# A change to a kernel

A Trainium2 kernel in raw Bass. Each change is traced through the code before it is run; then its result is given, and at the end why.

## The inputs

From the reference program:

~~~python
D_MODEL = 2048
BATCH = 1
SEQ = 256
DEPTH = 1
HEAD_DIM = 128
N_HEADS_DIFF = 6
N_HEADS_MOBA = 4
N_HEADS_DIL = 6
N_SELF_HEADS = N_HEADS_DIFF + N_HEADS_MOBA + N_HEADS_DIL
W_DIFF = N_HEADS_DIFF * HEAD_DIM
W_MOBA = N_HEADS_MOBA * HEAD_DIM
W_DIL = N_HEADS_DIL * HEAD_DIM
MIX_WIDTH = W_DIFF + W_MOBA + W_DIL
DIFF_QK_DIM = HEAD_DIM // 2
Q_BLOCK = 128
MOBA_BLOCK = 256
MOBA_TOPK = 3
MOBA_Q_CHUNK = 64
DIL_PAIRS = ((128, 1), (512, 4), (2048, 16))
DIL_BLOCK = 128
N_BUCKETS = 32
REL_MAX_DIST = 2048
N_MEM = 256
N_MEM_HEADS = 4
MEM_WIDTH = N_MEM_HEADS * HEAD_DIM
D_FF = 5632
CONV_WIDTH = 3
NORM_EPS = 1e-6
NEG_INF = -1e30
MIX_WIDTH_2 = D_MODEL
NSA_HEADS = 8
NSA_KV_HEADS = 2
HEAD_DIM_2 = MIX_WIDTH_2 // 2 // NSA_HEADS
NSA_WIDTH = NSA_HEADS * HEAD_DIM_2
GQA_GROUP = NSA_HEADS // NSA_KV_HEADS
KV_WIDTH = NSA_KV_HEADS * HEAD_DIM_2
ROPE_DIM = HEAD_DIM_2 // 4
ROPE_THETA = 500000.0
CMP_LEN = 32
CMP_STRIDE = 16
CMP_HIDDEN = 2 * HEAD_DIM_2
SEL_LEN = 64
def setup_inputs(seed=0):
    out = dict(first_inputs(seed))
    for name, value in second_inputs(seed + 1).items():
        if name != "x":
            out[name + "_2"] = value
    return out
def setup_inputs(seed=0):
    import zlib
    import numpy as np
    out = dict(_drawn_inputs(seed))
    spreads = {}
    factors = {'g_mix': 2.874,
     'diff_subln': 4.049,
     'g_cross': 8.0,
     'g_mem': 8.0,
     'g_ffn': 3.803,
     'conv_b': 8.0,
     'ff1_pre_g_2': 4.503,
     'ff1_post_g_2': 6.37,
     'mix_pre_g_2': 3.498,
     'mix_post_g_2': 13.6,
     'cmp_pos_k_2': 8.0,
     'nsa_gate_b_2': 50.085,
     'conv_b_2': 3.144,
     'rg_b_a_2': 54.164,
     'rg_b_i_2': 40.398,
     'attn_out_g_2': 27.918,
     'rec_out_g_2': 27.885,
     'ff2_pre_g_2': 22.925,
     'ff2_post_g_2': 37.391,
     'ple_pre_g_2': 34.612,
     'ple_post_g_2': 25.516,
     'cmp_pos_v_2': 6.571}
    for name, (base, spread) in spreads.items():
        noise = np.random.default_rng([zlib.crc32(name.encode()), seed]).standard_normal(out[name].shape)
        drawn = base * np.exp(spread * noise) if base else spread * noise
        out[name] = __import__('jax').numpy.asarray(drawn.astype(out[name].dtype))
    for name, factor in factors.items():
        out[name] = (out[name] * factor).astype(out[name].dtype)
    return out
~~~

## The kernel

This version passes the check below. Parts that the changes do not touch are left out, as marked.

~~~python
import math
from contextlib import ExitStack
import numpy as np
import concourse.bass as bass
from concourse import mybir
F32 = mybir.dt.float32
F32R = mybir.dt.float32r
I32 = mybir.dt.int32
ALU = mybir.AluOpType
ACT = mybir.ActivationFunctionType
AX_X = mybir.AxisListType.X
P = 128
T = 256
D = 2048
DC = D // P
FF = 5632
FC = FF // P
NB = 512
# ... lines 19 to 22 left out
SCALE = 128 ** -0.5
DIFF_SCALE = 64 ** -0.5
# ... lines 25 to 32 left out
VEC_AT = {}
# ... lines 34 to 55 left out
HEADS = [0, 1, 2, 3, 4, 5, 10, 11, 12, 13, 14, 15, 6, 7, 8, 9]
START = [1, 5, 9, 13, 17, 21, 41, 43, 46, 48, 51, 53, 57, 59, 62, 64]
LAG = [3 if h < 6 else 2 for h in HEADS]
OUT_AT = [h if h < 6 else ([42, 43, 6, 7][h - 6] if h < 10 else 36 + h - 10) for h in range(16)]
# ... lines 60 to 116 left out
    add = np.tile(np.where(dist >= 0, 0.0, NEG), (16, 1))
# ... lines 118 to 123 left out
        self.eng, self.sem, self.n, self.reg = eng, sem, 0, 0
# ... lines 125 to 133 left out
        self.first, self.per, self.reg = self.n, per, i * per
# ... lines 135 to 137 left out
def run_blocks(eng, ph, block, chain=None, per=0, peel=0):
# ... lines 139 to 153 left out
def program(nc, a, out):
    with ExitStack() as ctx:
        base = 16512
        at = {}
# ... lines 158 to 171 left out
        X = sb("X", "x", [P, DC, T])
        OPR = sb("OPR", "op", [P, DC, 2, T], F32R)
        OPF = sb("OPF", "op", [P, 8192])
        HR = sb("HR", "h", [P, FC, 2, T], F32R)
        HF = sb("HF", "h", [P, FC * 512])
        HFc = HF[:, :].rearrange("p (c t) -> p c t", t=T)
        vec = sb("vec", "vec", [P, NVEC])
        T1 = sb("T1", "t1", [P, 4, T])
        T2 = sb("T2", "t2", [P, 4, T])
        S = sb("S", "s", [P, 2688])
        RSTD = sb("RSTD", "rstd", [P, T])
        RSTDM = sb("RSTDM", "rstd_mem", [P, T])
        ident = sb("ident", "ident", [P, P])
        ones = sb("ones", "ones", [P, P])
        SM = sb("SM", "sm", [P, 64])
        acc = ctx.enter_context(nc.psum_tensor("acc", [P, 8, 512], F32))
        rtab_dram = nc.dram_tensor("rtab", [16, 512], F32)
        def sem(name):
            return ctx.enter_context(nc.semaphore(name))
# ... lines 191 to 198 left out
        tab_loaded, lam_loaded, mem_loaded = sem("tab_loaded"), sem("lam_loaded"), sem("mem_loaded")
        ssq_src, ssq_done, gp_chain = sem("ssq_src"), sem("ssq_done"), sem("gp_chain")
# ... lines 201 to 206 stand in the diff
        half_c = sem("half_c")
        half_mm = sem("half_mm")
        half_t1, half_y, post_sq, first_x = sem("half_t1"), sem("half_y"), sem("post_sq"), sem("first_x")
# ... lines 210 to 240 left out
        r_ps, sp_e, sp_es, r_ix, r_la, r_a, r_w, r_sw, r_gel, r_out = (
            sem("r_ps"), sem("sp_e"), sem("sp_es"), sem("r_ix"), sem("r_la"), sem("r_a"), sem("r_w"), sem("r_sw"), sem("r_gel"),
# ... lines 243 to 248 stand in the diff
        def t1_count(g):
            return g + 1 - (0 if g < 3 else 13 if g < 18 else 14 if g < 76 else 31)
# ... lines 251 to 256 left out
        def block_of(ph, c):
            return dict(u0=ph["u0"] + c * ph["upc"], upc=ph["upc"])
        def last_quarter(name):
            Y = OPF[:, 4096:8192].rearrange("p (c t) -> p c t", t=T)
            return {"final": (X[:, 12:16, :], ssq_src, SRC["final"] + 4),
                    "ff1_post": (Y[:, 12:16, :], acc_free, PH["in_c"]["c0"]),
                    "mix_post": (HFc[:, 12:16, :], wo_done, 4),
                    "ff2_post": (Y[:, 12:16, :], acc_free, PH["ple_gate"]["c0"]),
                    "ple_post": (HFc[:, 32:36, :], y_done, 4)}[name]
        def last_of(ph):
# ... lines 267 to 272 stand in the diff
        P_RAW, P_OP = 2048, 5
        PF = OPF[:, P_RAW:P_RAW + 512].rearrange("p (c t) -> p c t", t=T)
        def v(name, c=0, n=1):
            s = VEC_AT[name] + c
            return vec[:, s:s + n]
        NORMS = ["mix", "mem", "cross", "ffn", "final", "ff1_pre", "ff1_post", "mix_pre",
                 "attn", "rec", "mix_post", "ff2_pre", "ff2_post", "ple_pre", "ple_post"]
        N = {n: i for i, n in enumerate(NORMS)}
        PRE = {n: i for i, n in enumerate(["mix", "cross", "ffn", "ff1_pre", "mix_pre", "ff2_pre", "ple_pre"])}
# ... lines 282 to 284 left out
        FIRST_X = {n: i for i, n in enumerate(["mix_pre", "ff2_pre", "ple_pre"])}
        GG = SM[:, 0:16]
# ... lines 287 to 292 stand in the diff
        n = 0
        for name, k in OPS:
# ... lines 295 to 315 left out
        NMX, SUM, RZ = 0, 16, 32
# ... lines 317 to 341 left out
        POSF, TURNS, RED = (HF[0:32, NP + T * k:NP + T * (k + 1)] for k in (1, 2, 3))
# ... lines 343 to 364 left out
        def _(sp):
# ... lines 366 to 426 left out
            for s, unit in enumerate(STAGE):
                if s < 8:
                    continue
                if unit[0] == "w":
                    _, _, col, u = unit
                    src = a["w_in_2"][256 * u:256 * u + 256, col:col + NB].rearrange("(k p) n -> p k n", p=P)
                elif unit[0] == "c":
                    src = a[("cmp_k_w1_2", "cmp_v_w1_2")[unit[1]]][512 * unit[2]:512 * unit[2] + 512, :]\
                        .rearrange("(l p) n -> p l n", p=P)
                elif unit[0] == "g":
                    src = a["w_in_2"][1024 * unit[1]:1024 * unit[1] + 1024, 2560:2560 + P].rearrange("(k p) n -> p k n", p=P)
                else:
                    src = a[("rg_w_a_2", "rg_w_i_2")[unit[1]]].rearrange("h i j -> i h j")
# ... lines 440 to 459 left out
        def _(pe):
            def stat(name, src, bank=7, wait=True):
                pe.wait_ge(colsum_ready, N[name] + 1)
                pe.wait_ge(ones_set, 3)
                pe.matmul(acc[:, bank, 0:T], ones[:, :], src, start=True, stop=True).then_inc(stat_ready, 1)
                if wait:
                    pe.wait_ge(var_ready, N[name] + 1)
            colsum = S[:, 1024:1280]
            def keep_busy(name, n):
                x = T1R[:, 0:2, :] if name == "mix_post" else OPR[:, 0, :, :] if name == "ple_post" else HR[:, 0, :, :]
                for _ in range(n):
                    pe.matmul(acc[:, post_bank(name) - 3, :], x[:, 0, 0:P], x, start=True, stop=True)
            def proj_part(c, k, some):
                s = (PH["ple_p"]["u0"] + c) % SLOTS
                x = OPR[:, P_OP + k, :, :]
                for t in some:
# ... lines 476 to 478 left out
                    pe.matmul(dst, w_hi, x[:, 0, :], start=k == 0 and t % 2 == 0, stop=False, skip_group_check=True)
# ... lines 480 to 505 stand in the diff
                    proj_part(1, 1, range(4)).then_inc(units_used, 1)
                    pe.wait_ge(acc_free, last_of(PH[UNDER[name]]) + 1)
                    pe.wait_ge(lo_done, PH["ple_p"]["u0"] + 3)
# ... lines 509 to 516 stand in the diff
                pe.wait_ge(ones_set, 3)
                pe.matmul(acc[:, stat_bank(ph), 0:T], ones[:, :], colsum, start=True, stop=True).then_inc(stat_ready, 1)
# ... lines 519 to 528 left out
            def gemm(name, opr, ready, tiles=4, norm=None, after=None, cross=False, half=None, post=False):
# ... lines 530 to 533 left out
                def block(c, i):
# ... lines 535 to 544 left out
                    for v in range(2 * ph["upc"] if paired else ph["upc"]):
# ... lines 546 to 552 left out
                        if behind_final:
                            pe.wait_ge(final_sum, 1)
                            pe.wait_ge(ones_set, 3)
                            pe.matmul(acc[:, b + 3, 0:T], ones[:, :], colsum, start=True, stop=True).then_inc(stat_ready, 1)
# ... lines 557 to 565 left out
                        def chunk(k, some):
                            x = opr(chunks * u + k)
                            last = u == ph["upc"] - 1 and k == chunks - 1
# ... lines 569 to 1008 left out
        def _(act):
# ... lines 1010 to 1025 left out
            def splits(ph, c, i, first=0, end=None):
                for u in range(first, ph["upc"] if end is None else end):
                    n = ph["u0"] + c * ph["upc"] + u + LEAD
                    if n < UNITS:
                        split(n, i, ph["upc"])
                    if ph["name"] == "down" and c >= 1 and 8 <= u < 12:
                        operand_hi(4 * (c - 1) + u - 8)
            def operand_hi(k):
                if k == 0:
                    act.wait_ge(gg_ready, 1)
                if k % 4 == 0:
                    act.wait_ge(ssq_src, SRC["final"] + k // 4 + 1)
                act.activation(OPR[:, k, 0, :], X[:, k, :], ACT.Copy, scale=GG[:, k:k + 1]).then_inc(xs_hi, 1)
            def take(ph, c, i, tiles=4, used=None):
                g = ph["c0"] + c
                if used is None:
                    act.wait_ge(units_used, i * (2 * ph["upc"]) + (ph["u0"] + (c + 1) * ph["upc"]))
# ... lines 1043 to 1047 left out
                act.activation(T1[:, 0:tiles, :], acc[:, b:b + tiles, T:2 * T], ACT.Copy).then_inc(t1_full, 1)
# ... lines 1049 to 1060 left out
            def take_halves(ph, name):
# ... lines 1062 to 1064 left out
                act.wait_ge(half_mm, POSTS[name] + 1)
                act.activation(T1[:, 0:2, :], acc[:, b:b + 2, T:2 * T], ACT.Copy).then_inc(half_t1, 1)
                act.wait_ge(units_used, ph["u0"] + ph["cbs"] * ph["upc"])
                act.activation(T1[:, 2:4, :], acc[:, b + 2:b + 4, T:2 * T], ACT.Copy).then_inc(t1_full, 1)
            def post_squares(name):
                src, done, count = last_quarter(name)
                act.wait_ge(colsum_ready, N[name] + 1)
                for h in range(2):
                    if h == 0:
# ... lines 1074 to 1079 stand in the diff
                ph = PH[name]
                def block(c, i):
# ... lines 1082 to 1087 left out
                        return
                    if name == "w_in" and c >= 3:
# ... lines 1090 to 1096 stand in the diff
                    if not first:
                        splits(ph, c, i, 1 if norm and isinstance(i, int) and c == (2 if name in PAIRED else 1) else 0)
                    take(ph, c, i, tiles)
                    if first:
                        split(ph["u0"] + ph["upc"] + LEAD, 0)
                        std(norm, bank=stat_bank(ph))
                    after(c, i)
                run_blocks(act, ph, block, peel=2 if post else 1 if norm else 0)
            def std(name, width=D, bank=7, factor=1.0):
                act.wait_ge(stat_ready, N[name] + 1)
# ... lines 1107 to 1112 stand in the diff
                act.activation(HFc[:, 20 + 4 * c:24 + 4 * c, :], acc[:, b:b + 2, :].rearrange("p b (x t) -> p (b x) t", t=T),
                               ACT.Copy).then_inc(p_out, 1)
            def prep(src, gain, dst, norm=None, ph=None, sq=None, start=0):
                paired = ph and ph["name"] in PREP_PAIRED
                for c in range(start, DC):
                    if norm == "ple_pre" and c == 2:
                        proj_copy(1)
                        split(ph["u0"] + 1, 0)
                    if norm == "ple_pre" and c == 4:
# ... lines 1122 to 1129 left out
                    elif norm in FIRST_X and c < 3:
                        act.wait_ge(first_x, 3 * FIRST_X[norm] + c + 1)
# ... lines 1132 to 1137 stand in the diff
                        if norm != "ple_pre" or c > 5:
                            split(ph["u0"] + c - 1, 0)
# ... lines 1140 to 1142 left out
                if ph and not paired:
                    for u in range(DC // 2 - 3, ph["upc"]):
                        split(ph["u0"] + LEAD + u, 0)
            def square(name, g):
                act.activation(sq_at(name, g), X[:, 4 * g:4 * g + 4, :].rearrange("p c t -> p (c t)"), ACT.Square)\
                   .then_inc(sq_done, 1)
            act.wait_ge(vec_loaded, 16)
            for u in range(DC // 2):
                if u % 2 == 0:
                    act.wait_ge(x_in[u // 2], 16)
                for c in (2 * u, 2 * u + 1):
                    act.activation(OPR[:, c, 0, :], X[:, c, :], ACT.Copy, scale=v("g_mix", c)).then_inc(xs_hi, 1)
# ... lines 1155 to 1161 left out
            act.activation(SM[:, LAMS + 2:LAMS + 4], SM[:, LAMS:LAMS + 2], ACT.Exp).then_inc(lam_exp, 1)
# ... lines 1163 to 1170 left out
            def q_rev(p):
# ... lines 1172 to 1180 left out
                act.activation(Qrev[p % 2], HFc[:, QC[h], ::-1], ACT.Copy,
                               scale=DIFF_SCALE if h < 6 else SCALE).then_inc(a_q, 1)
            def exps(m):
# ... lines 1184 to 1187 left out
                act.activation(P_sb[m % 2][:, 0:256], S_sb[m % 2][:, 0:256], ACT.Exp,
                               bias=SM[:, NMX + i:NMX + i + 1], accum_out=SM[:, SUM + i:SUM + i + 1])
                act.activation(P_sb[m % 2][:, 256:384], S_sb[m % 2][:, 256:384], ACT.Exp,
                               bias=SM[:, NMX + i + 1:NMX + i + 2],
# ... lines 1192 to 1197 left out
            def o_hi(p):
                act.wait_ge(a_o, p + 1)
                src = acc[:, 7, 0:T][:, ::-1]
# ... lines 1201 to 1295 left out
            def ff_up(name, f, conv, norm):
                ph = PH[name]
                def silu(j, i, gate, n, between):
                    act.wait_ge(g_pre, i + n)
                    if conv:
                        for t in range(4):
                            act.activation(SIL[:, t, :], gate[:, t, :], ACT.Identity,
                                           scale=vec[:, bass.ds(i * 4 + (VEC_AT["conv_w"] + 2 * FC + 4 * j + t), 1)],
                                           bias=vec[:, bass.ds(i * 4 + (VEC_AT["conv_b"] + 4 * j + t), 1)])\
# ... lines 1305 to 1310 left out
                def high(j, i, n):
                    act.wait_ge(u_mul, i + n)
                    act.activation(HR[:, bass.ds(i * 4 + 4 * j, 4), 0, :], T2[:, :, :], ACT.Copy).then_inc(hid_hi, 1)
# ... lines 1314 to 1345 left out
            for g in range(4):
                act.wait_ge(ssq_src, SRC["ff1_pre"] + g + 1)
                square("ff1_pre", g)
                split(u0 + 7 + 2 * g, 0)
                split(u0 + 8 + 2 * g, 0)
# ... lines 1351 to 1357 stand in the diff
            act.dma_start(POS[:, :], a["pos"].partition_broadcast(32)).then_inc(pos_loaded, 16)
            n0, g0 = PH["nsa"]["u0"] - 8, PH["nsa"]["c0"]
# ... lines 1360 to 1362 left out
            std("mix_pre", bank=3)
            split(n0 + 10, 0)
            split(n0 + 11, 0)
            def high_part(c):
                act.wait_ge(cb_f, 2 - c)
                act.activation(windows_at(c, 0), WIN.rearrange("p (l x) -> p l x", x=30), ACT.Copy).then_inc(cb_hi, 1)
# ... lines 1369 to 1371 left out
            def n_exp(h):
# ... lines 1373 to 1375 left out
                for i, (lo, hi) in enumerate(SEG):
                    e = act.activation(nsa_e[h % 2][:, lo:hi], nsa_s[h % 2][:, lo:hi], ACT.Exp,
                                       bias=SM[:, 8 * (h % 2) + i:8 * (h % 2) + i + 1],
                                       accum_out=SM[:, NSUM[h % 2] + i:NSUM[h % 2] + i + 1])
                e.then_inc(n_p, 1)
            def n_copy(h):
# ... lines 1382 to 1386 left out
                act.activation(ptt[:, :, :], acc[:, 4:6, 0:384], ACT.Copy).then_inc(n_pt, 1)
            def n_out(h):
                act.wait_ge(n_o, h + 1)
                act.activation(HFc[:, OF + h, :], acc[:, 6, 0:T], ACT.Copy).then_inc(n_of, 1)
# ... lines 1391 to 1394 left out
            def head_squares(first, h):
                dst = T2 if h else S[:, 0:1024].rearrange("p (c t) -> p c t", t=T)
                act.activation(dst[:, :, :], HFc[:, first + 4 * h:first + 4 * h + 4, :], ACT.Square).then_inc(head_sq, 1)
# ... lines 1398 to 1401 left out
            for s in range(8, 84):
# ... lines 1403 to 1427 left out
                if s == 49:
                    act.wait_ge(gb_loaded, 16)
                    act.wait_ge(acc_free, g0 + 5)
                    act.activation(HFc[0:24, ZG, :], HFc[0:24, ZG, :], ACT.Sigmoid,
                                   bias=SM[0:24, 56:57]).then_inc(gt_sig, 1)
# ... lines 1433 to 1438 left out
                if s in CONV0:
                    act.wait_ge(acc_free, g0 + (6 if s < 60 else 7))
                    for k in CONV0[s]:
                        act.activation(XC[:, k, :], HFc[:, ZX + k, :], ACT.Identity,
                                       scale=v("conv_w_2", 24 + k), bias=v("conv_b_2", k)).then_inc(r_c0, 1)
# ... lines 1444 to 1459 left out
            def rec_hi(c):
                act.activation(OPR[:, c, 0, :], XC[:, c, :], ACT.Copy, scale=v("rec_out_g_2", c)).then_inc(xs_hi, 1)
            ph = PH["wo_a"]
            for n in range(16):
# ... lines 1464 to 1474 left out
                if n == 5:
                    act.wait_ge(r_ix, 1)
                    act.activation(XC, LA, ACT.Tanh, scale=-1.0).then_inc(r_a, 1)
                if n == 6:
                    act.wait_ge(r_a, 2)
                    act.activation(LA, LA, ACT.Exp, scale=2.0).then_inc(r_a, 1)
                if n == 7:
                    act.wait_ge(r_w, 1)
                    act.activation(XC, LA, ACT.Sqrt).then_inc(r_sw, 1)
# ... lines 1484 to 1490 left out
            for n in range(16):
                if n < 15:
                    split(ph["u0"] + n + LEAD, 0)
# ... lines 1494 to 1500 stand in the diff
                if c == 0:
                    act.dma_start(PF, a["p"].rearrange("(c p) t -> p c t", p=P)).then_inc(p_loaded, 16)
                if c == 1:
                    act.wait_ge(p_loaded, 16)
                    act.activation(OPR[:, P_OP:P_OP + 2, 0, :], PF, ACT.Copy).then_inc(xs_hi, 1)
            gemm("ff2_down", early_p, post="ff2_post")
# ... lines 1507 to 1513 stand in the diff
            act.activation(HR[:, 8:10, 0, :], HF[:, 12288:12800].rearrange("p (c t) -> p c t", t=T),
                           ACT.Copy).then_inc(xs_hi, 1)
# ... lines 1516 to 1518 left out
            def scale_y(g):
                act.wait_ge(y_done, g + 1)
                for c in range(4 * g, 4 * g + 4):
                    ins = act.activation(YG[:, c, :], HFc[:, 20 + c, :], ACT.Copy, scale=v("ple_post_g_2", c))
                ins.then_inc(y_scaled, 1)
# ... lines 1524 to 1540 left out
            take(gb, 1, 0)
            take_halves(PH["ple_pl"], "ple_post")
# ... lines 1543 to 1549 stand in the diff
        def _(dve):
            chain = Chain(dve, dve_chain)
            def bc(ap2, n):
                return ap2.rearrange("p (x t) -> p x t", x=1).to_broadcast([ap2.shape[0], n, T])
            def split(u, i, upc=0):
                s = u % SLOTS
                dve.wait_ge(hi_done, i * (2 * upc) + (u + 1))
                dve.tensor_tensor(wl[:, s, :], raw[:, s, :], wh[:, s, :].bitcast(F32), ALU.subtract)\
                   .then_inc(lo_done, 1)
            def splits(ph, c, i, first=0, end=None):
                for u in range(first, ph["upc"] if end is None else end):
                    n = ph["u0"] + c * ph["upc"] + u + LEAD
                    if n < UNITS:
                        split(n, i, ph["upc"])
                    if ph["name"] == "down" and c >= 1 and 8 <= u < 12:
                        operand_lo(4 * (c - 1) + u - 8)
# ... lines 1566 to 1576 left out
            def collect_half(ph, name, h, dst, done):
# ... lines 1578 to 1583 left out
                dve.tensor_tensor(dst, acc[:, b:b + 2, 0:T], T1[:, 2 * h:2 * h + 2, :], ALU.add).then_inc(done, 1)
# ... lines 1585 to 1591 left out
            def v_rows(g, used, b, at):
# ... lines 1593 to 1595 left out
                for t in range(2):
                    ins = dve.tensor_scalar(HFc[:, 4 * at:4 * at + 4, P * t:P * t + P],
# ... lines 1598 to 1654 left out
            def residual(norm):
                def evac(ph, c, i, halves=None):
                    dve.wait_ge(ssq_src, i * 2 + (SRC[norm] + c))
                    if halves:
                        for h in range(2):
# ... lines 1660 to 1667 left out
                            dve.tensor_tensor(x, x, t, ALU.add).then_inc(ssq_src if h else half_y, 1)
# ... lines 1669 to 1672 left out
                    dve.tensor_tensor(x, x, T2[:, :, :], ALU.add).then_inc(ssq_src, 1)
                return evac
            def to_y(y, first):
                def evac(ph, c, i, halves=None):
                    if halves:
                        for h in range(2):
                            at = first + 4 * c + 2 * h
# ... lines 1680 to 1684 left out
            def fold(name, last=None):
# ... lines 1686 to 1689 left out
                if last is not None:
                    chain(dve.tensor_tensor(T2[:, :, :], T2[:, :, :], SSQ4, ALU.add))
                    chain(dve.tensor_tensor(S[:, 2048:2560].rearrange("p (c t) -> p c t", t=T), T2[:, 0:2, :],
                                            T2[:, 2:4, :], ALU.add))
                else:
                    chain(dve.tensor_tensor(S[:, 2048:2560], S[:, 0:512], S[:, 512:1024], ALU.add))
                dve.tensor_tensor(S[:, 1024:1280], S[:, 2048:2304], S[:, 2304:2560], ALU.add)\
                   .then_inc(colsum_ready, 1)
            def rstd(name, dst=RSTD):
                n = N[name]
# ... lines 1700 to 1705 stand in the diff
                dve.wait_ge(sq_added, 3 * PRE[name] + g)
            def late_norm(name, unit):
# ... lines 1708 to 1710 left out
                rstd(name)
            def prep(first, src, gain, dst, ph=None, update=None, sq=None, start=0):
                paired = ph and ph["name"] in PREP_PAIRED
                for c in range(start, DC):
                    if ph and not paired and c >= 6 and c % 2 == 0:
# ... lines 1716 to 1722 stand in the diff
                        update(c // 4)
                    dve.wait_ge(xs_hi, first + c + 1)
                    dve.scalar_tensor_tensor(dst[:, c, 1, :], src(c), v(gain, c), dst[:, c, 0, :].bitcast(F32),
                                             ALU.mult, ALU.subtract).then_inc(xs_lo, 1)
                    if c == 1 and sq in FIRST_X:
                        update(0, 2)
                        if sq != "ple_pre":
                            split(ph["u0"] + 3, 0)
                    if c == 2 and sq == "ple_pre":
# ... lines 1732 to 1742 left out
                if ph and not paired:
                    for u in range(DC // 2 - 3, ph["upc"]):
                        split(ph["u0"] + LEAD + u, 0)
                        if sq and u < DC // 2 - 1:
# ... lines 1747 to 1758 stand in the diff
                        dve.wait_ge(done, before + g)
                    for c in range(4 * g, 4 * g + 4):
                        ins = dve.scalar_tensor_tensor(T2[:, c % 4, :], y[:, first + c, :], v(gain, c), RSTD[:, :],
                                                       ALU.mult, ALU.mult)
                        chain.tick(ins)
                    chain.wait()
                    x = X[:, 4 * g:4 * g + 4, :]
                    dve.tensor_tensor(x, x, T2[:, :, :], ALU.add).then_inc(done, 1)
                return update
            dve.memset(SM[:, 60:61], EPS).then_inc(ones_set, 1)
            dve.memset(SM[:, 61:62], 4.0 * EPS).then_inc(ones_set, 1)
            dve.memset(ones[:, :], 1.0).then_inc(ones_set, 1)
# ... lines 1771 to 1791 left out
            dve.tensor_reduce(SM[:, LAMS:LAMS + 2], prod, AX_X, ALU.add).then_inc(lam_sum, 1)
# ... lines 1793 to 1950 left out
            def ff_up(name, f, conv, norm):
# ... lines 1952 to 1970 left out
                def first_pair():
                    n = 11 * f + 1
                    collect_pair(ph, norm, [T2[:, :, :], G[:, :, :]])
                    dve.tensor_tensor(T2[:, :, :], T2[:, :, :], bc(RSTD[:, :], 4), ALU.mult).then_inc(g_pre, 1)
# ... lines 1975 to 1983 left out
                def pair(j, i):
# ... lines 1985 to 1990 left out
                    dve.tensor_tensor(G[:, :, :], T2[:, :, :], bc(RSTD[:, :], 4), ALU.mult).then_inc(g_pre, 1)
# ... lines 1992 to 2007 left out
            Y = OPF[:, 4096:8192].rearrange("p (c t) -> p c t", t=T)
            dve.tensor_tensor(GG, v("g_final", 0, 16), v("ff1_pre_g_2", 0, 16), ALU.mult).then_inc(gg_ready, 1)
# ... lines 2010 to 2016 stand in the diff
            dve.tensor_tensor(S[:, 1024:1280], S[:, 1024:1280], S[:, 2048:2304], ALU.add).then_inc(final_sum, 1)
            split(u0 + 3, 0)
            rstd("final", RSTDM)
            split(u0 + 4, 0)
            split(u0 + 5, 0)
            for g in range(4):
# ... lines 2023 to 2025 left out
                for c in range(4 * g, 4 * g + 4):
                    ins = dve.scalar_tensor_tensor(X[:, c, :], X[:, c, :], v("g_final", c), RSTDM[:, :],
                                                   ALU.mult, ALU.mult)
                    if c % 4 == 3:
                        ins.then_inc(ssq_src, 1)
# ... lines 2031 to 2035 left out
                add_square("ff1_pre", g)
# ... lines 2037 to 2045 stand in the diff
            collect(PH["in_c"], 0, 0, T2[:, :, :])
            rstd("mix_pre")
            collected(PH["in_c"], 0, 0)
            dve.tensor_tensor(HFc[:, 8:12, :], T2[:, :, :], bc(RSTD[:, :], 4), ALU.mult).then_inc(proj_out, 1)
# ... lines 2050 to 2056 left out
            def rotary_angles():
# ... lines 2058 to 2063 left out
                src = POSF
                for part in (6.28125, 1.9350051879882812e-3, 2.0 * math.pi - 6.28125 - 1.9350051879882812e-3):
                    chain(dve.scalar_tensor_tensor(RED, TURNS, -part, src, ALU.mult, ALU.add))
                    src = RED
# ... lines 2068 to 2088 left out
            def rotate(j, chunk, bank):
                part = S[0:32, 1600 + 512 * (j % 2):2112 + 512 * (j % 2)].rearrange("p (c t) -> p c t", t=T)
# ... lines 2091 to 2301 left out
            def wo_r_halves(ph):
                for h in range(2):
                    t, y = T2[:, 2 * h:2 * h + 2, :], HFc[:, 12 + 2 * h:14 + 2 * h, :]
                    if h == 0:
                        dve.wait_ge(half_mm, POSTS["mix_post"] + 1)
# ... lines 2307 to 2316 left out
            for n in range(16):
                if n == 13:
                    early_fold("mix_post")
                if n % 4 == 3:
# ... lines 2321 to 2323 left out
                    else:
                        dve.wait_ge(units_used, ph["u0"] + n + 1)
                        dve.tensor_tensor(T2[:, :, :], shared_tiles(ph["c0"] + c), bc(RSTDM[:, :], 4), ALU.mult)\
# ... lines 2327 to 2329 left out
                        dve.tensor_tensor(y, y, T2[:, :, :], ALU.add).then_inc(wo_done, 1)
                if n < 15:
# ... lines 2332 to 2340 stand in the diff
                plain_y(ph, c, i, halves)
                if c == 1:
                    dve.wait_ge(xs_hi, XS["p"] + 1)
                    dve.tensor_tensor(OPR[:, P_OP:P_OP + 2, 1, :], PF, OPR[:, P_OP:P_OP + 2, 0, :].bitcast(F32),
# ... lines 2345 to 2353 stand in the diff
            def gate(c):
                return HFc[:, 4 * c:4 * c + 4, :]
            def proj(c):
                return HFc[:, 20 + 4 * c:24 + 4 * c, :]
            def apply_rstd(c):
                dve.tensor_tensor(gate(c), gate(c), bc(RSTD[:, :], 4), ALU.mult).then_inc(pg_pre, 1)
# ... lines 2360 to 2386 left out
            for h in range(2):
                t = T2[:, 2 * h:2 * h + 2, :]
                collect_half(PH["ple_pl"], "ple_post", h, t, acc_free if h else half_c)
                if h == 0:
                    dve.wait_ge(pg_sig, 4)
                    dve.wait_ge(half_c, 3)
                else:
# ... lines 2394 to 2406 stand in the diff
            chain = Chain(gp, gp_chain)
            ssq = S[:, 0:1024].rearrange("p (c t) -> p c t", t=T)
            sq = S[:, 1024:2048].rearrange("p (c t) -> p c t", t=T)
            def squares(name, groups, ready, first, step=1):
                n = N[name]
                if n >= 1:
                    gp.wait_ge(var_ready, n)
                for g, src in enumerate(groups):
                    gp.wait_ge(ready, first + step * g)
                    if g == 0:
                        ins = gp.tensor_tensor(ssq, src, src, ALU.mult)
                    else:
                        chain(gp.tensor_tensor(sq, src, src, ALU.mult))
                        ins = gp.tensor_tensor(ssq, ssq, sq, ALU.add)
                    if g + 1 < len(groups):
                        chain(ins)
                ins.then_inc(ssq_done, 1)
            def four(t, first=0, n=4):
                return [t[:, first + 4 * g:first + 4 * g + 4, :] for g in range(n)]
            Y = OPF[:, 4096:8192].rearrange("p (c t) -> p c t", t=T)
# ... lines 2427 to 2461 left out
~~~

## The check

Each version is built for the chip and then run in the instruction-level simulator with its race detector on. The run must end, and the outputs must be finite and agree with the reference within bounds. A version can fail by a data race, a semaphore race, a deadlock, NaN or inf, wrong values, a read of memory that it has not written, or a refusal by the build. The simulator fills memory that was never written with NaN and refuses most reads of bytes that still belong to an earlier tile.

## Change 1, to the kernel above

~~~diff
--- before.py
+++ after.py
@@ -201,6 +201,7 @@
         colsum_ready, stat_ready = sem("colsum_ready"), sem("stat_ready")
         sq_done, sq_added = sem("sq_done"), sem("sq_added")
         var_ready, rstd_ready = sem("var_ready"), sem("rstd_ready")
+        root_ready, row_ready = sem("root_ready"), sem("row_ready")
         final_sum, gg_ready = sem("final_sum"), sem("gg_ready")
         dve_chain = sem("dve_chain")
         ones_set = sem("ones_set")
@@ -243,6 +244,7 @@
             sem("r_out"))
         pg_pre, pg_sig = sem("pg_pre"), sem("pg_sig")
         out_done, y_scaled = sem("out_done"), sem("y_scaled")
+        y_part = sem("y_part")
         YG = HFc[:, 52:68, :]
         def bank_of(g):
             return 4 * ((g + 1) % 2) if g < PH["in_c"]["c0"] else 4 * (g % 2)
@@ -267,6 +269,9 @@
             return ph["c0"] + ph["cbs"] - 1
         def post_bank(name):
             return 7 if name == "mix_post" else (bank_of(last_of(PH[UNDER[name]])) + 4) % 8 + 3
+        def row_of(name):
+            return acc[:, post_bank(name), T:2 * T]
+        ROOT, RECIP = SM[:, 58:60], SM[:, 62:64]
         def proj_bank(c):
             last = bank_of(last_of(PH["ff2_down"]))
             return ((last + 4) % 8, last, last + 2)[c]
@@ -287,6 +292,7 @@
         POSTS = {n: i for i, n in enumerate(["final", "ff1_post", "mix_post", "ff2_post", "ple_post"])}
         UNDER = {"final": "down", "ff1_post": "ff1_down", "mix_post": "wo_r", "ff2_post": "ff2_down", "ple_post": "ple_pl"}
         HALF_T1 = {n: i + 1 for i, n in enumerate(["final", "ff1_post", "ff2_post", "ple_post"])}
+        BEHIND = {"mix_pre": "ff1_post", "ff2_pre": "mix_post", "ple_pre": "ff2_post"}
         SRC = {n: 4 * i for i, n in enumerate(["ffn", "final", "ff1_pre", "mix_pre", "ff2_pre",
                                                "ple_pre"])}
         XS = {}
@@ -480,26 +486,40 @@
                     pe.matmul(dst, w_hi, x[:, 1, :], start=False, stop=False, skip_group_check=True)
                     mm = pe.matmul(dst, w_lo, x[:, 0, :], start=False, stop=k == 1, skip_group_check=True)
                 return mm
+            def token_sums(name, src, first, last):
+                for h in range(2):
+                    mm = pe.matmul(acc[:, post_bank(name), P * h:P * h + P], src[:, P * h:P * h + P], ones[:, :],
+                                   start=first and h == 0, stop=last, skip_group_check=True)
+                return mm
+            def spread(name):
+                pe.wait_ge(root_ready, POSTS[name])
+                for h in range(2):
+                    mm = pe.matmul(row_of(name)[:, P * h:P * h + P], RECIP[:, h:h + 1].to_broadcast([P, P]), ident[:, :],
+                                   start=h == 0, stop=True, skip_group_check=True)
+                mm.then_inc(row_ready, 1)
             def post_stat(name):
                 pe.wait_ge(colsum_ready, N[name] + 1)
                 pe.wait_ge(acc_free, last_of(PH[UNDER[name]]))
-                pe.matmul(acc[:, post_bank(name), 0:T], ones[:, :], colsum, start=True, stop=False)
+                token_sums(name, colsum, True, False)
                 if name == "ff2_post":
                     pe.wait_ge(xs_lo, XS["p"] + 1)
                     pe.wait_ge(lo_done, PH["ple_p"]["u0"] + 1)
                     proj_part(0, 0, range(4))
                     proj_part(0, 1, (0, 1))
                 else:
-                    keep_busy(name, 12 if name == "ple_post" else 8)
+                    keep_busy(name, 12 if name == "ple_post" else 5 if name == "ff1_post" else 8)
                 for h in range(2):
-                    pe.wait_ge(post_sq, 2 * POSTS[name] + h + 1)
                     for k in range(2):
+                        pe.wait_ge(post_sq, 3 * POSTS[name] + (2 + k if h else 1))
                         at = 512 * h + T * k
-                        mm = pe.matmul(acc[:, post_bank(name), 0:T], ones[:, :], S[:, at:at + T],
-                                       start=False, stop=h == 1 and k == 1)
+                        mm = token_sums(name, S[:, at:at + T], False, h == 1 and k == 1)
                 mm.then_inc(stat_ready, 1)
                 if name == "ff2_post":
                     proj_part(0, 1, (2, 3)).then_inc(units_used, 1)
+                elif name != "ple_post":
+                    keep_busy(name, 2)
+                spread(name)
+                if name == "ff2_post":
                     pe.wait_ge(half_y, POSTS[name] + 1)
                     pe.wait_ge(lo_done, PH["ple_p"]["u0"] + 2)
                     proj_part(1, 0, range(4))
@@ -509,8 +529,9 @@
                     proj_part(2, 0, range(4))
                     proj_part(2, 1, range(4)).then_inc(units_used, 1)
                 elif name != "ple_post":
-                    keep_busy(name, 16 if name == "final" else 20)
-                pe.wait_ge(var_ready, N[name] + 1)
+                    keep_busy(name, 5 if name == "final" else 7)
+                if name != "ple_post":
+                    pe.wait_ge(rstd_ready, N[name] + 1)
             def late_stat(norm, ph):
                 pe.wait_ge(acc_free, ph["c0"] + (2 if ph["name"] in PAIRED else 0 if ph["name"] == "ple_gb" else 1))
                 pe.wait_ge(colsum_ready, N[norm] + 1)
@@ -1074,6 +1095,9 @@
                         act.wait_ge(half_y, POSTS[name] + 1)
                     else:
                         act.wait_ge(done, count)
+                        for c in (2, 3):
+                            act.activation(S[:, T * c:T * c + T], src[:, c, :], ACT.Square).then_inc(post_sq, 1)
+                        return
                     act.activation(S[:, 512 * h:512 * (h + 1)], src[:, 2 * h:2 * h + 2, :].rearrange("p c t -> p (c t)"),
                                    ACT.Square).then_inc(post_sq, 1)
             def gemm(name, after=lambda c, i: None, tiles=4, norm=None, post=None):
@@ -1090,7 +1114,9 @@
                         splits(ph, c, i)
                         return
                     if post and c == 3:
-                        splits(ph, c, i, 0, ph["upc"] - 1)
+                        splits(ph, c, i, 0, ph["upc"] - 2)
+                        act.activation(SM[:, 57:58], SM[:, 60:61], ACT.Sqrt)
+                        splits(ph, c, i, ph["upc"] - 2, ph["upc"] - 1)
                         take_halves(ph, post)
                         post_squares(post)
                         return
@@ -1107,6 +1133,14 @@
                 act.wait_ge(ones_set, 3)
                 act.activation(S[:, 2304:2304 + T], acc[:, bank, 0:T], ACT.Sqrt, scale=1.0 / (width * factor * factor),
                                bias=SM[:, 60:61] if factor == 1.0 else SM[:, 61:62]).then_inc(var_ready, 1)
+            def post_std(name, factor=1.0):
+                act.wait_ge(stat_ready, N[name] + 1)
+                act.wait_ge(ones_set, 3)
+                act.activation(ROOT, acc[:, post_bank(name), 0:T:P], ACT.Sqrt, scale=1.0 / (D * factor * factor),
+                               bias=SM[:, 60:61] if factor == 1.0 else SM[:, 61:62]).then_inc(var_ready, 1)
+            def keep_row(name):
+                act.wait_ge(y_part, POSTS[name])
+                act.activation(RSTD[:, :], row_of(name), ACT.Copy).then_inc(rstd_ready, 1)
             def proj_copy(c):
                 act.wait_ge(units_used, PH["ple_p"]["u0"] + c + 1)
                 b = proj_bank(c)
@@ -1132,6 +1166,8 @@
                     elif norm in SRC and (c % 4 == 0 or c == 3 and norm in FIRST_X):
                         act.wait_ge(ssq_src, SRC[norm] + c // 4 + 1)
                     act.activation(dst(c), src(c), ACT.Copy, scale=v(gain, c)).then_inc(xs_hi, 1)
+                    if norm in BEHIND and c == 0:
+                        keep_row(BEHIND[norm])
                     if c == 1 and norm in FIRST_X and norm != "ple_pre":
                         split(ph["u0"] + 3, 0)
                     if paired and c >= 5 and c % 2 == 1:
@@ -1351,7 +1387,7 @@
             split(u0 + 15, 0)
             ff_up("ff1_up", 1, False, "ff1_pre")
             gemm("ff1_down", post="ff1_post")
-            std("ff1_post", bank=post_bank("ff1_post"), factor=0.5)
+            post_std("ff1_post", 0.5)
             prep(lambda c: X[:, c, :], "mix_pre_g_2", lambda c: OPR[:, c, 0, :], "mix_pre", PH["in_c"], "mix_pre")
             act.dma_start(HF[0:32, NSW:NSW + 33], a["cst"][0:32, CST_SWAP:CST_SWAP + 33]).then_inc(mask_loaded, 16)
             act.dma_start(HF[:, NT:NT + 444], a["cst"][:, CST_MASK:CST_MASK + 444]).then_inc(mask_loaded, 16)
@@ -1494,7 +1530,7 @@
                 if n == 2:
                     std("rec", 1024)
             post_squares("mix_post")
-            std("mix_post")
+            post_std("mix_post")
             prep(lambda c: X[:, c, :], "ff2_pre_g_2", lambda c: OPR[:, c, 0, :], "ff2_pre", PH["ff2_up"], "ff2_pre")
             ff_up("ff2_up", 2, False, "ff2_pre")
             def early_p(c, i):
@@ -1507,7 +1543,7 @@
             act.dma_start(HF[:, 12288:12800].rearrange("p (c t) -> p c t", t=T),
                           a["p"].rearrange("(c p) t -> p c t", p=P)).then_inc(p_loaded, 16)
             split(PH["ple_gate"]["u0"], 0)
-            std("ff2_post", bank=post_bank("ff2_post"), factor=0.5)
+            post_std("ff2_post", 0.5)
             proj_copy(0)
             prep(lambda c: X[:, c, :], "ple_pre_g_2", lambda c: OPR[:, c, 0, :], "ple_pre", PH["ple_gate"], "ple_pre")
             act.wait_ge(p_loaded, 32)
@@ -1543,7 +1579,7 @@
             sigmoid(3)
             act.activation(SM[:, 62:63], SM[:, 60:61], ACT.Sqrt)
             post_squares("ple_post")
-            std("ple_post", bank=post_bank("ple_post"))
+            post_std("ple_post")
             scale_y(2)
             scale_y(3)
         @block.vector
@@ -1700,6 +1736,10 @@
                 dve.wait_ge(var_ready, n + 1)
                 dve.reciprocal(dst[:, :], S[:, 2304:2304 + T]).then_inc(rstd_ready, 1)
                 dve.wait_ge(rstd_ready, n + 1)
+            def post_rstd(name):
+                dve.wait_ge(var_ready, N[name] + 1)
+                dve.reciprocal(RECIP, ROOT).then_inc(root_ready, 1)
+                dve.wait_ge(row_ready, POSTS[name])
             def add_square(name, g):
                 dve.wait_ge(sq_done, 4 * PRE[name] + g + 1)
                 dve.tensor_tensor(S[:, 0:1024], S[:, 0:1024], sq_at(name, g), ALU.add).then_inc(sq_added, 1)
@@ -1716,7 +1756,9 @@
                         split(ph["u0"] + LEAD + c // 2 - 3, 0)
                     if update and c == 0:
                         update(0, 0)
-                        update(0, 1)
+                        update(0, 1, 0)
+                    elif update and c == 1:
+                        update(0, 1, 1)
                     elif update and c == 2:
                         update(0, 3)
                     elif update and c % 4 == 0:
@@ -1747,12 +1789,21 @@
                             add_square(sq, u - (DC // 2 - 3) + 1)
             def prep_x(first, gain, ph, sq, update=None, start=0):
                 prep(first, lambda c: X[:, c, :], gain, OPR, ph, update, sq, start)
-            def post_norm(y, first, gain, done, before=0):
-                def update(g, one=None):
+            def post_norm(name, y, first, gain, done, before=0):
+                def update(g, one=None, part=None):
                     if one is not None:
                         t, x = T2[:, one, :], X[:, one, :]
-                        chain(dve.scalar_tensor_tensor(t, y[:, first + one, :], v(gain, one), RSTD[:, :],
-                                                       ALU.mult, ALU.mult))
+                        if one == 2:
+                            dve.wait_ge(rstd_ready, N[name] + 1)
+                        if part != 1:
+                            ins = dve.scalar_tensor_tensor(t, y[:, first + one, :], v(gain, one),
+                                                           RSTD[:, :] if one > 1 else row_of(name), ALU.mult, ALU.mult)
+                            if part == 0:
+                                ins.then_inc(y_part, 1)
+                                return
+                            chain(ins)
+                        else:
+                            dve.wait_ge(y_part, POSTS[name])
                         dve.tensor_tensor(x, x, t, ALU.add).then_inc(done if one == 3 else first_x, 1)
                         return
                     if g >= 1:
@@ -2010,7 +2061,7 @@
             ff_up("up", 0, True, "ffn")
             gemm("down", residual("final"), post="final")
             u0 = PH["ff1_up"]["u0"]
-            dve.wait_ge(post_sq, 2)
+            dve.wait_ge(post_sq, 3)
             chain(dve.tensor_tensor(S[:, 2048:2560], S[:, 0:512], S[:, 512:1024], ALU.add))
             chain(dve.tensor_tensor(S[:, 2048:2304], S[:, 2048:2304], S[:, 2304:2560], ALU.add))
             dve.wait_ge(colsum_ready, N["final"] + 1)
@@ -2037,9 +2088,9 @@
             fold("ff1_pre")
             ff_up("ff1_up", 1, False, "ff1_pre")
             gemm("ff1_down", to_y(Y, 0), post="ff1_post")
-            rstd("ff1_post")
+            post_rstd("ff1_post")
             prep_x(XS["mixp"], "mix_pre_g_2", PH["in_c"], "mix_pre",
-                   post_norm(Y, 0, "ff1_post_g_2", ssq_src, SRC["mix_pre"]))
+                   post_norm("ff1_post", Y, 0, "ff1_post_g_2", ssq_src, SRC["mix_pre"]))
             n0, g0 = PH["nsa"]["u0"] - 8, PH["nsa"]["c0"]
             split(n0 + 8, 0)
             split(n0 + 9, 0)
@@ -2332,9 +2383,9 @@
                     split(ph["u0"] + n + LEAD, 0)
                 if n == 2:
                     rstd("rec", RSTDM)
-            rstd("mix_post")
+            post_rstd("mix_post")
             prep_x(XS["ff2"], "ff2_pre_g_2", PH["ff2_up"], "ff2_pre",
-                   post_norm(HFc, 0, "mix_post_g_2", ssq_src, SRC["ff2_pre"]))
+                   post_norm("mix_post", HFc, 0, "mix_post_g_2", ssq_src, SRC["ff2_pre"]))
             ff_up("ff2_up", 2, False, "ff2_pre")
             plain_y = to_y(Y, 0)
             def y_and_p(ph, c, i, halves=None):
@@ -2345,9 +2396,9 @@
                                       ALU.subtract).then_inc(xs_lo, 1)
             gemm("ff2_down", y_and_p, post="ff2_post")
             split(PH["ple_gate"]["u0"], 0)
-            rstd("ff2_post")
+            post_rstd("ff2_post")
             prep_x(XS["ple"], "ple_pre_g_2", PH["ple_gate"], "ple_pre",
-                   post_norm(Y, 0, "ff2_post_g_2", ssq_src, SRC["ple_pre"]))
+                   post_norm("ff2_post", Y, 0, "ff2_post_g_2", ssq_src, SRC["ple_pre"]))
             dve.wait_ge(xs_hi, XS["pl"] + 1)
             dve.tensor_tensor(HR[:, 8:10, 1, :], HF[:, 12288:12800].rearrange("p (c t) -> p c t", t=T),
                               HR[:, 8:10, 0, :].bitcast(F32), ALU.subtract).then_inc(xs_lo, 1)
@@ -2394,13 +2445,13 @@
                     collected(PH["ple_pl"], 0, 0)
                 dve.tensor_tensor(HFc[:, 32 + 2 * h:34 + 2 * h, :], t, HFc[:, 12 + 2 * h:14 + 2 * h, :], ALU.mult)\
                    .then_inc(y_done if h else half_y, 1)
-            rstd("ple_post")
+            post_rstd("ple_post")
             for n, (first, last) in enumerate(OUT_GROUPS):
                 k = last - first
                 dve.wait_ge(y_scaled, first // 4 + 1)
                 if n >= 1:
                     dve.wait_ge(out_done, n)
-                chain(dve.tensor_tensor(T2[:, 0:k, :], YG[:, first:last, :], bc(RSTD[:, :], k), ALU.mult))
+                chain(dve.tensor_tensor(T2[:, 0:k, :], YG[:, first:last, :], bc(row_of("ple_post"), k), ALU.mult))
                 dve.tensor_tensor(X[:, first:last, :], X[:, first:last, :], T2[:, 0:k, :], ALU.add).then_inc(out_done, 1)
         @block.gpsimd
         def _(gp):
~~~

### Trace

1. The diff, in order.
   - New semaphores `root_ready`, `row_ready`, `y_part`.
   - `row_of(name)` is columns 256:512 of the post bank. `ROOT` is SM 58:60 and `RECIP` is SM 62:64. `BEHIND` maps mix_pre, ff2_pre and ple_pre to the post norm that comes before each.
   - PE: `token_sums` and `spread` are added, `post_stat` uses them, `post_sq` counts go to 3 per post, `keep_busy` counts shrink, and the closing wait moves from `var_ready` to `rstd_ready` (none for ple_post).
   - ACT: the second half of `post_squares` becomes two instructions. A dummy Sqrt goes into SM 57. `post_std` and `keep_row` are added, and `prep` calls `keep_row` after c=0.
   - DVE: `post_rstd` is added. `update(0,1)` is split in two parts around c=0 and c=1. `post_norm` takes a name, the first rows read PSUM, the final wait is `post_sq` 3, and the output loop reads `row_of("ple_post")`.

2. Sums in `token_sums`. The output is `src[:, 128h:128h+128].T @ ones`, so row m of block h holds the sum over partitions for token 128h+m, in all 128 columns. `acc[:, bank, 0:T:P]` takes columns 0 and 128, a [128,2] read into `ROOT`. The shapes and values agree.

3. Do the start flags lose a sum? h=0 carries start=True. The Trainium skill's PSUM page says this clears the written bits over the whole 2 KiB bank on the quadrants written, leaving data alone. Then h=1 with start=False meets clear bits and overwrites. The next four calls (h 0,1; k 0,1) use start=False and accumulate on both blocks. `keep_busy` writes bank post_bank-3, and `proj_part` uses banks last+4, last+5, then last and last+1, then last+2 and last+3, while the post bank is last+7 mod 8. None of them clears these bits.

4. `spread`: out[m,n] = sum over k of recip[k,h]*ident[k,n] = recip[n,h], on every partition m. Block h lands at columns 256+128h, so row_of[m, t] is the reciprocal root of token t. h=0 clears the bank's bits and h=1 overwrites. The old sums at columns 0:256 keep their data and are no longer needed, since `root_ready` follows `var_ready`. The stationary operand is a step-0 view of SBUF fp32, partitions from dim 0, which fits one start address plus step and count pairs.

5. Counts. POSTS is final 0, ff1_post 1, mix_post 2, ff2_post 3, ple_post 4. `root_ready` rises once per `post_rstd`: 1, 2, 3, 4, matching `root_ready >= POSTS`. `row_ready` follows with 1, 2, 3, 4. `y_part` rises in ff1, mix and ff2 to 1, 2, 3, matching both waits. Would `post_stat("final")` spoil this by an extra `row_ready`? The final statistic is issued inside the next gemm, after `final_sum`, with its own `stat_ready` increment. A second one from `post_stat` would shift every later `stat_ready` count in the passing code, so final does not go through `post_stat`.

6. `post_sq`: final gives 1, 2, 3 and DVE waits for 3. ff1_post gives 4, 5, 6, and PE waits 4 (k=0,1), then 5, then 6. ple_post gives 13, 14, 15 and PE waits 13, 14, 15. The destinations for c=2,3 are S 512:768 and 768:1024, exactly the slices PE reads at `at = 512 + 256k`.

7. `rstd_ready` counts. For ff1_post (N=6) the increment to 7 now comes from ACT. DVE waits for it in `update(0,2)` before `rstd("mix_pre")` raises it to 8, so two engines' increments cannot swap. The preceding DVE increment reaches ACT through `root_ready`, `row_ready` and `y_part`. For ple_post (N=14) nobody increments, and neither the new PE code nor `post_rstd` waits for 15.

8. Deadlock in prep? DVE c=0: `update(0,0)` gives `first_x` +1, `update(0,1,0)` gives `y_part`, then it waits for the first `xs_hi`. ACT c=0 waits `first_x`, writes, increments `xs_hi`, then `keep_row` waits `y_part`, already issued on DVE without needing ACT. DVE c=1: part 1 waits `y_part`, adds, gives `first_x`; ACT c=1 runs; DVE then reaches `update(0,2)`, which waits `rstd_ready`, given by `keep_row` before ACT's c=1. `update(0,3)` comes at c=2. The chain runs on.

9. Deadlock around ff2_post? PE gives `units_used` for projection unit 0 before `spread`, so `proj_copy(0)` is satisfied. `spread` needs DVE `post_rstd`, which is preceded by a split of the first ple_gate unit, three beyond ple_p's first. Could its slot need projection unit 1 or 2 used, now behind `spread`? Only with one or two slots. The definition of `SLOTS` is left out, but likely there are more than two slots. `proj_copy(1)` comes at ACT c=2, after `keep_row`, and PE's unit 1 follows `spread`. No cycle.

10. Bank conflicts. Post bank order: PE sums, `stat_ready`, ACT Sqrt, `var_ready`, DVE reciprocal, `root_ready`, PE spread, `row_ready`, DVE reads for rows 0 and 1, `y_part`, ACT copy, `rstd_ready`, PE's next gemm. Each handover has a wait. PE's short `keep_busy` runs use a different bank. For ple_post only DVE reads the bank after `row_ready`, while ACT's `scale_y` is in SBUF.

11. Bank 7 for mix_post: does `row_of` overwrite a wo_r tile still unread? `root_ready` comes from DVE after all its wo_r collects, and after ACT's `var_ready`, which follows `post_squares`, so earlier readers of columns 256:512 are past.

12. `RECIP` against the old dummy `act.activation(SM[:, 62:63], SM[:, 60:61], ACT.Sqrt)`. It is a real overlap in column 62. PE's last earlier read is ff2_post's `spread`; ACT has since consumed `rstd`-gated and `units_used`-gated work that PE issued later. DVE's next write waits `var_ready` from a later ACT instruction, and ScalarE's queue is strict FIFO. The dummy value is therefore replaced before ple_post's `spread` reads it.

13. SM 57, 58:60 and 63: printed users are 0:48 in parts, 56:57, 60, 61 and the lambda columns. The definition of `LAMS` and `NSUM` is left out, so a clash is neither shown nor excluded. The writes fall at the ends of down, ff1_down, wo_r, ff2_down and ple_pl, away from the attention temporaries.

14. RSTD: its new writer ACT waits `y_part`, after all earlier DVE readers in order; later DVE rows wait `rstd_ready`. PSUM operands: `scalar_tensor_tensor` and the ple_post multiply each have one PSUM and one SBUF tensor, within VectorE's limit of one. ACT writes fp32 only to SBUF.

15. `gp.wait_ge(var_ready, n)` still implies that PE has read colsum and S 0:1024. The dummy Sqrt only moves a table load; `splits` around it still covers units 0 to upc-2 without a gap. S 2304:2560 is no longer written by posts, and `post_rstd` does not read it.

16. Weighing: no fault follows from the printed lines. The riskiest access is DVE reading `row_of` in PSUM while ACT and PE share that bank; it is closed by `act.wait_ge(y_part, POSTS[name])` and PE's `rstd_ready` wait. What remains is the left-out SM column map. The forecast is a pass.

Verdict before the run: it passes the check (chance of passing: 85 in 100).

### Result

The version passed the check. It also gave the right result on a Trainium2 chip.

## Why change 1 passed

A near version failed with a data race:

~~~text
RaceCondition: Single-core race (core 0)
READ(S_59) without proper synchronization with prior op WRITE(S_59) which is Activation instruction #752, but this READ is only synchronized with Activation instructions through #751.
Prior Instruction I-18693 : ACT Activation out=[dt.float32@S_59_set+768:[[2688, 128], [1, 256]]] in=[dt.float32@X_51_set+3840:[[4096, 128], [1, 256]], 0, 1, 0] func=ActivationFunctionType.Square  update:S[post_sq]++1
[cut]
~~~

From that version to this one:

~~~diff
--- before.py
+++ after.py
@@ -493,5 +493,5 @@
                 return mm
             def spread(name):
-                pe.wait_ge(root_ready, POSTS[name] + 1)
+                pe.wait_ge(root_ready, POSTS[name])
                 for h in range(2):
                     mm = pe.matmul(row_of(name)[:, P * h:P * h + P], RECIP[:, h:h + 1].to_broadcast([P, P]), ident[:, :],
@@ -1740,5 +1740,5 @@
                 dve.wait_ge(var_ready, N[name] + 1)
                 dve.reciprocal(RECIP, ROOT).then_inc(root_ready, 1)
-                dve.wait_ge(row_ready, POSTS[name] + 1)
+                dve.wait_ge(row_ready, POSTS[name])
             def add_square(name, g):
                 dve.wait_ge(sq_done, 4 * PRE[name] + g + 1)
@@ -2062,5 +2062,5 @@
             gemm("down", residual("final"), post="final")
             u0 = PH["ff1_up"]["u0"]
-            dve.wait_ge(post_sq, 2)
+            dve.wait_ge(post_sq, 3)
             chain(dve.tensor_tensor(S[:, 2048:2560], S[:, 0:512], S[:, 512:1024], ALU.add))
             chain(dve.tensor_tensor(S[:, 2048:2304], S[:, 2048:2304], S[:, 2304:2560], ALU.add))
~~~

The easiest place to break is the split of the second half of `post_squares`. It now issues two `ACT.Square` instructions, for c=2 and c=3, so each post raises `post_sq` three times. The last of them writes `S[:, 768:1024]`. For `final`, DVE then reads `S[:, 0:512]` and `S[:, 512:1024]` in one add. `dve.wait_ge(post_sq, 3)` holds that add until all three squares have completed.

The near version kept `dve.wait_ge(post_sq, 2)`. Its message names the prior write as the Activation Square with output at S+768, 256 wide, and input at X+3840, which is chunk 15. That is the third increment. The read is "only synchronized with Activation instructions through #751", one short of #752. The message does not print the reader; likely it is the DVE add behind that wait. The rule comes from the code's counts and the message: a wait must cover every increment whose write the reader uses.

PE's side is counted too: `3 * POSTS[name] + (2 + k if h else 1)` gives 4, 5, 6 for `ff1_post` and 13, 14, 15 for `ple_post`, and k picks the slice just written.

The trace in hindsight. The forecast was right. Step 6 decided it for the race in the near version's message: it counts 1, 2, 3 for `final`, has DVE wait for 3, and places c=3 in S 768:1024, the range in that message.

Step 15 is false in "S 2304:2560 is no longer written by posts". `final` is in `POSTS`, and DVE still writes `S[:, 2048:2560]` for it, after which `rstd("final", RSTDM)` reads `S[:, 2304:2304 + T]`.

Step 13 rested on the left-out `LAMS` and `NSUM`. The pass shows no harmful clash in those SM columns in the simulator, and the right result on the chip agrees. Step 9 guessed at the slot count; the run ended, so its feared cycle is absent.

To carry over. When one semaphore-raising instruction is split into several, recount every wait on that semaphore on every engine, including a special-case reader outside the common path, and match each count to the slice read.
